# A change to a kernel

A Trainium2 kernel in Tile for eight cores. Each change is traced through the code before it is run; then its result is given, and at the end why.

## The inputs

From the reference program:

~~~python
D_MODEL = 2048
BATCH = 1
SEQ = 256
DEPTH = 1
SSM_HEAD_DIM = 64
SSM_HEADS = D_MODEL // SSM_HEAD_DIM
D_SSM = SSM_HEADS * SSM_HEAD_DIM
SSM_GROUPS = 8
HEADS_PER_GROUP = SSM_HEADS // SSM_GROUPS
D_STATE = 128
CONV_WIDTH = 4
SSD_CHUNK = 128
D_XBC = D_SSM + 2 * SSM_GROUPS * D_STATE
ATT_HEAD_DIM = 128
ATT_HEADS = D_MODEL // ATT_HEAD_DIM
D_ATT = ATT_HEADS * ATT_HEAD_DIM
DILATION_PAIRS = ((128, 1), (512, 4), (2048, 16))
ATT_BLOCK = 128
D_MIX = D_SSM + D_ATT
IN_SPLITS = (D_SSM,
             D_SSM + D_XBC,
             D_SSM + D_XBC + SSM_HEADS,
             D_SSM + D_XBC + SSM_HEADS + D_ATT,
             D_SSM + D_XBC + SSM_HEADS + 2 * D_ATT)
D_IN_PROJ = D_SSM + D_XBC + SSM_HEADS + 3 * D_ATT
D_FF = 4 * D_MODEL
EPS = 1e-6
kernel_name = "hymba_ssd_dilated_swa_sqrelu"
_drawn_inputs = setup_float32
def setup_float32(seed: int = 0) -> dict:
    key = jax.random.key(0)
    ks = jax.random.split(key, 16)
    L = DEPTH
    def gain(k, n):
        return 1.0 + 0.1 * jax.random.normal(k, (L, n), jnp.float32)
    dt0 = jnp.exp(jax.random.uniform(ks[5], (L, SSM_HEADS), jnp.float32,
                                     math.log(1e-3), math.log(1e-1)))
    dt_bias = dt0 + jnp.log(-jnp.expm1(-dt0))
    return {
        "x": jax.random.normal(ks[0], (BATCH, SEQ, D_MODEL), jnp.float32),
        "norm_mix_pre": gain(ks[1], D_MODEL),
        "w_in": jax.random.normal(ks[2], (L, D_MODEL, D_IN_PROJ), jnp.float32) * D_MODEL ** -0.5,
        "conv_w": jax.random.normal(ks[3], (L, CONV_WIDTH, D_XBC), jnp.float32) * CONV_WIDTH ** -0.5,
        "conv_b": 0.01 * jax.random.normal(ks[4], (L, D_XBC), jnp.float32),
        "dt_bias": dt_bias,
        "a_log": jnp.log(jax.random.uniform(ks[6], (L, SSM_HEADS), jnp.float32, 1.0, 16.0)),
        "d_skip": gain(ks[7], SSM_HEADS),
        "ssm_norm_w": gain(ks[8], D_SSM),
        "w_out": jax.random.normal(ks[9], (L, D_MIX, D_MODEL), jnp.float32) * D_MIX ** -0.5,
        "norm_mix_post": gain(ks[10], D_MODEL),
        "norm_mlp_pre": gain(ks[11], D_MODEL),
        "w_up": jax.random.normal(ks[12], (L, D_MODEL, D_FF), jnp.float32) * D_MODEL ** -0.5,
        "w_down": jax.random.normal(ks[13], (L, D_FF, D_MODEL), jnp.float32) * D_FF ** -0.5,
        "norm_mlp_post": gain(ks[14], D_MODEL),
    }
def setup_float32(seed=0):
    import zlib
    import numpy as np
    out = dict(_drawn_inputs(seed))
    spreads = {}
    factors = {'conv_b': 5.587}
    for name, (base, spread) in spreads.items():
        noise = np.random.default_rng([zlib.crc32(name.encode()), seed]).standard_normal(out[name].shape)
        drawn = base * np.exp(spread * noise) if base else spread * noise
        out[name] = __import__('jax').numpy.asarray(drawn.astype(out[name].dtype))
    for name, factor in factors.items():
        out[name] = (out[name] * factor).astype(out[name].dtype)
    return out
def setup_inputs():
    return {k: jnp.asarray(v).astype(jnp.bfloat16) for k, v in setup_float32(0).items()}
~~~

## The kernel

This version passes the check below. Parts that the changes do not touch are left out, as marked.

~~~python
import numpy as np
import ml_dtypes
import concourse.bass as bass
from concourse import mybir
F32 = mybir.dt.float32
BF = mybir.dt.bfloat16
A = mybir.ActivationFunctionType
O = mybir.AluOpType
AX = mybir.AxisListType
G8 = [list(range(8))]
EPS = 1e-6
D = 2048
# ... lines 13 to 26 left out
def _tables():
    bf = ml_dtypes.bfloat16
    ident = np.eye(128, dtype=np.float32)
# ... lines 30 to 32 left out
    upper = (f >= p).astype(np.float32)
    def bias(dist):
# ... lines 35 to 45 left out
    tab = np.concatenate(
        [ssm_mask.astype(bf), upper.astype(bf), ohi, dhi, olo, dlo], axis=1
    )
    return ident.astype(bf), np.ascontiguousarray(tab)
def kernel(tc, ins, outs):
    nc = tc.nc
    pe, act, dve, pool, sp = nc.tensor, nc.scalar, nc.vector, nc.gpsimd, nc.sync
    pid = sp.partition_id()
# ... lines 54 to 56 left out
    ident_d = nc.inline_tensor(ident_np, name="ident_tab")
    tab_d = nc.inline_tensor(tab_np, name="mask_tab")
    def dep(a, b):
        tc.add_manual_dep(
            a.ins,
            b.ins.name,
# ... lines 63 to 65 left out
    with tc.sbuf_pool(name="sb", bufs=1) as sb, tc.psum_pool(name="ps", bufs=1) as psp:
        def S(shape, dt, name, tag=None):
            return sb.tile(shape, dt, name=name, tag=tag or name)
        def P(shape, dt, name, tag, bufs):
            return psp.tile(shape, dt, name=name, tag=tag, bufs=bufs)
        xt = [S([128, D], BF, f"xt{h}") for h in range(2)]
        ident = S([128, 128], BF, "ident")
        tab = S([128, 768], BF, "tab")
# ... lines 74 to 82 stand in the diff
        pool.dma_start(out=rowsB[0:8, :], in_=cw[:, bass.ds(pidg * 256, 256)].rearrange("k (t p) -> k t p", p=128))
        pool.dma_start(out=rowsB[8:12, :], in_=cw[:, bass.ds(pidg * 128 + 2048, 128)])
        pool.dma_start(out=rowsB[12:16, :], in_=cw[:, bass.ds(pidg * 128 + 3072, 128)])
        pool.dma_start(out=rowsB[16:18, :], in_=cb[bass.ds(pidg * 256, 256)].rearrange("(t p) -> t p", p=128))
        pool.dma_start(out=rowsB[18:19, :], in_=ins["conv_b"][0:1, bass.ds(pidg * 128 + 2048, 128)])
        pool.dma_start(out=rowsB[19:20, :], in_=ins["conv_b"][0:1, bass.ds(pidg * 128 + 3072, 128)])
        pool.dma_start(out=rowsB[20:22, :], in_=ins["ssm_norm_w"][0].rearrange("(t p) -> t p", p=128))
        dtb = S([128, 4], BF, "dtb")
        alog = S([128, 4], BF, "alog")
        dsk = S([128, 4], BF, "dsk")
        pool.dma_start(out=dtb[:], in_=ins["dt_bias"][0:1, :].broadcast_to([128, 4]))
        pool.dma_start(out=alog[:], in_=ins["a_log"][0:1, :].broadcast_to([128, 4]))
        pool.dma_start(out=dsk[:], in_=ins["d_skip"][0:1, :].broadcast_to([128, 4]))
        act.dma_start(out=tab[:], in_=tab_d[:])
        wpost = S([128, 256], BF, "wpost")
# ... lines 98 to 101 left out
        def wdma(out, in_, depth=4):
            d = sp.dma_start(out=out, in_=in_)
            if len(paced) >= depth:
                dep(d, paced[-depth])
# ... lines 106 to 112 stand in the diff
        wq = S([128, 16, 256], BF, "wq", tag="wq2")
        wv = S([128, 16, 256], BF, "wv", tag="wq3")
        def wload(tile, col, width, off=0, halves=2):
            n = 16 // halves
            for i in range(halves):
# ... lines 118 to 128 stand in the diff
        wod = ins["w_out"][0].rearrange("(t p) c -> p t c", p=128)
        for i in range(4):
            wdma(wo[i // 2][:, i % 2 * 8:(i % 2 + 1) * 8, :], wod[:, i * 8:(i + 1) * 8, :])
        for h in range(2):
            wdma(xs_loc[:, h, :], x[h * 128:(h + 1) * 128, bass.ds(pid * 256, 256)])
# ... lines 134 to 143 stand in the diff
            w = S([128, 16, 256], BF, f"wd{q}", tag=f"wq{4 + q}")
            for i in range(4):
                wdma(w[:, i * 4:(i + 1) * 4, :], wdd[:, q * 16 + i * 4:q * 16 + (i + 1) * 4, :], depth=3)
            wd.append(w)
        yS_s = [S([128, 256], BF, f"yS_s{h}") for h in range(2)]
        yA_s = [S([128, 256], BF, f"yA_s{h}") for h in range(2)]
        mx_s = [S([128, 264], BF, f"mx_s{h}") for h in range(2)]
        hs_s = [S([128, 256], BF, f"hs_s{h}") for h in range(2)]
        hd_s = [[S([128, 512], BF, f"hd_s{h}{j}") for j in range(2)] for h in range(2)]
        ff_s = [S([128, 264], BF, f"ff_s{h}") for h in range(2)]
        yS_g = [S([128, 8, 256], BF, f"yS_g{h}", tag=f"gx{h}") for h in range(2)]
# ... lines 155 to 163 stand in the diff
                inc = cc.remote_dma_broadcast_einops(d, src[:], remote_sem=sem, repeat="R p f -> S p R f")
                cc.wait_inc(sem, inc, acquire=[d])
            ones = S([128, 128], F32, "ones")
# ... lines 167 to 176 stand in the diff
                m = S([128, 1], F32, name + "m")
                y = S([128, 1], F32, name + "y")
                t = S([128, 1], F32, name + "t")
                dve.tensor_scalar(out=v[:], in0=in_, scalar1=scale, scalar2=EPS, op0=O.mult, op1=O.add)
                dve.tensor_scalar(out=t[:].bitcast(I32), in0=v[:].bitcast(I32), scalar1=1, scalar2=None,
                                  op0=O.logical_shift_right)
                dve.tensor_scalar(out=y[:].bitcast(I32), in0=t[:].bitcast(I32), scalar1=-1, scalar2=0x5F3759DF,
                                  op0=O.mult, op1=O.add)
                dve.tensor_scalar(out=m[:], in0=v[:], scalar1=-0.5, scalar2=None, op0=O.mult)
                for n in range(3):
                    dve.tensor_scalar(out=t[:], in0=y[:], scalar1=y[:], scalar2=m[:], op0=O.mult, op1=O.mult)
                    dve.tensor_scalar(out=out if n == 2 else y[:], in0=t[:], scalar1=1.5, scalar2=y[:], op0=O.add, op1=O.mult)
            def rsqrt_pool(out, in_, scale, name):
                v = S([128, in_.shape[1]], F32, name + "v")
                dve.tensor_scalar(out=v[:], in0=in_, scalar1=scale, scalar2=EPS, op0=O.mult, op1=O.add)
                pool.tensor_tensor(out=out, in0=v[:], in1=mh[:, 0:in_.shape[1]], op=O.pow)
            uT = S([128, 16, 256], BF, "uT")
            xrT = S([128, 16, 256], BF, "xrT")
            xw2T = xrT
            ssx = S([128, 2], F32, "ssx")
            junkb = S([128, D], BF, "junkb", tag="tmpb")
            junk = S([128, 512], BF, "junk")
# ... lines 199 to 204 stand in the diff
                        c = (p * 8 + k) * 128
                        pe.transpose(px[:, k, :], xt[h][:, c:c + 128], ident[:])
                    if (h, p) == (1, 0):
                        for k in range(8):
                            act.activation(out=uT[:, k, hsl], in_=px[:, k, :], func=A.Copy, scale=vT[:, k:k + 1])
                    else:
                        dve.tensor_tensor(
                            out=uT[:, p * 8:(p + 1) * 8, hsl], in0=px[:],
                            in1=vT[:, p * 8:(p + 1) * 8].unsqueeze(2).broadcast_to([128, 8, 128]), op=O.mult)
                    xps.append((h, p, px))
                act.activation(out=junkb[:], in_=xt[h][:], func=A.Square, accum_out=ssx[:, h:h + 1])
            for h, p, px in xps:
                act.copy(out=xrT[:, p * 8:(p + 1) * 8, h * 128:(h + 1) * 128], in_=px[:])
            rstd = S([128, 2], F32, "rstd")
            rsqrt_pool(rstd[:], ssx[:], 1.0 / D, "rstd")
            hrstd = S([128, 2], F32, "hrstd")
            dve.tensor_scalar(out=hrstd[:], in0=rstd[:], scalar1=0.5, scalar2=None, op0=O.mult)
            vT2 = S([128, 22], F32, "vT2")
            cwT = S([128, 20], F32, "cwT")
            rbc = S([128, 256], F32, "rbc")
            rbq = S([128, 256], F32, "rbq")
            dgf = [S([128, 128], F32, f"dgf{h}") for h in range(2)]
            for h in range(2):
                dve.tensor_scalar(out=dgf[h][:], in0=ident[:], scalar1=rstd[:, h:h + 1], scalar2=None, op0=O.mult)
            def scales():
                prb = P([128, 256], F32, "prb", "a", 4)
                for h in range(2):
                    pe.matmul(prb[:, h * 128:(h + 1) * 128], lhsT=ones[:], rhs=dgf[h][:], start=True, stop=True)
                dve.tensor_copy(out=rbc[:], in_=prb[:])
                dve.tensor_scalar(out=rbq[:], in0=rbc[:], scalar1=128.0 ** -0.5, scalar2=None, op0=O.mult)
                pr2 = P([128, 8, 128], BF, "pr2", "a", 4)
                pe.transpose(pr2[:, 0, 0:22], rowsB[:], ident[0:22, 0:22])
                dve.tensor_copy(out=vT2[:], in_=pr2[:, 0, 0:22])
                dve.tensor_scalar(out=cwT[:], in0=vT2[:, 0:20], scalar1=0.5, scalar2=None, op0=O.mult)
# ... lines 239 to 255 stand in the diff
                acc = S([128, 256], F32, f"acc{ct}", tag=f"acc{ct % 2}")
                act.activation(out=acc[:], in_=pj[:, 0:256], func=A.Identity, scale=cwT[:, wi[0]:wi[0] + 1],
                               bias=cwT[:, bi:bi + 1])
                for k in range(1, 4):
                    dve.scalar_tensor_tensor(out=acc[:], in0=pj[:, k:k + 256], scalar=cwT[:, wi[k]:wi[k] + 1],
# ... lines 261 to 291 stand in the diff
                                     op0=O.max, op1=O.add)
            da = S([128, 2, 4], F32, "da")
            dve.scalar_tensor_tensor(out=da[:], in0=dtv[:], scalar=-1.0,
                                     in1=aneg[:].unsqueeze(1).broadcast_to([128, 2, 4]), op0=O.mult, op1=O.mult)
            dah = S([128, 2, 4], BF, "dah")
# ... lines 297 to 313 stand in the diff
                pe.matmul(pacs[:, h, :], lhsT=upper, rhs=dal[:, h, :], start=False, stop=True)
            nacs = S([128, 2, 4], F32, "nacs")
# ... lines 316 to 324 stand in the diff
                for r in range(4):
                    pe.matmul(pR[:, r, :], lhsT=dah[:, h, r:r + 1].broadcast_to([128, 128]), rhs=upper, start=True, stop=False)
                    pe.matmul(pR[:, r, :], lhsT=dal[:, h, r:r + 1].broadcast_to([128, 128]), rhs=upper, start=False, stop=False)
                    pe.matmul(pR[:, r, :], lhsT=ident[:], rhs=smask, start=False, stop=True)
# ... lines 329 to 363 stand in the diff
                for r in range(4):
                    pe.matmul(py[:, r * 64:(r + 1) * 64], lhsT=MTs[h][:, r, :], rhs=xdts[h][:, r * 64:(r + 1) * 64],
                              start=False, stop=(r == 3))
                yg = S([128, 256], BF, f"yg{h}")
                if h == 0:
                    dve.tensor_tensor(out=yg[:], in0=py[:], in1=g[h][:], op=O.mult)
# ... lines 370 to 376 stand in the diff
                    dve.tensor_tensor(out=yg[:], in0=ysum[:], in1=g[h][:], op=O.mult)
                act.activation(out=junk[:, 0:256], in_=yg[:], func=A.Square, accum_out=s2[:, h:h + 1])
                r2g = S([128, 1], F32, f"r2g{h}")
# ... lines 380 to 511 stand in the diff
                inc = cc2.remote_dma_broadcast_einops(d, src[:], remote_sem=sem, repeat="R p f -> S p R f")
                cc2.wait_inc(sem, inc, acquire=[d])
            for h in range(2):
                bcast2(hs_g[h], hs_s[h])
            def final(h):
                F = S([128, 1], F32, f"F{h}")
                dve.tensor_reduce(out=F[:], in_=ff_g[h][:, :, 256:258], axis=AX.XY, op=O.add)
                rr = r2[h]
                dve.tensor_scalar(out=F[:], in0=F[:], scalar1=rr[:, 2:3], scalar2=None, op0=O.mult)
                rs = S([128, 1], F32, f"rs{h}")
                rsqrt_pool(rs[:], F[:], 1.0 / D, f"rs{h}")
                dve.tensor_tensor(out=rs[:], in0=rs[:], in1=rr[:, 1:2], op=O.mult)
                o = S([128, 8, 256], BF, f"o{h}", tag=f"xt{h}")
                for q in range(2):
                    rsl = slice(q * 4, (q + 1) * 4)
                    if q == 0:
                        dve.tensor_scalar(out=o[:, rsl, :], in0=ff_g[h][:, rsl, 0:256], scalar1=rs[:], scalar2=None, op0=O.mult)
                    else:
                        act.activation(out=o[:, rsl, :], in_=ff_g[h][:, rsl, 0:256], func=A.Copy, scale=rs[:])
                    dve.tensor_tensor(out=o[:, rsl, :], in0=o[:, rsl, :], in1=hs_g[h][:, rsl, :], op=O.add)
                    sp.dma_start(out=outs[0][0, h * 128:(h + 1) * 128, q * 1024:(q + 1) * 1024],
                                 in_=o[:, rsl, :].rearrange("p a b -> p (a b)"))
            for h in range(2):
# ... lines 535 to 545 left out
                st = S([128, 1], F32, f"stf{h}")
# ... lines 547 to 553 left out
~~~

## The check

Each version is built for the chip and then run in the instruction-level simulator with its race detector on. The run must end, and the outputs must be finite and agree with the reference within bounds. A version can fail by a data race, a semaphore race, a deadlock, NaN or inf, wrong values, a read of memory that it has not written, or a refusal by the build. The simulator fills memory that was never written with NaN and refuses most reads of bytes that still belong to an earlier tile. Tile gives a tile its slot at its first write; tiles of one tag take their slots in the order in which the code first writes them, while other ready work may be reordered; a deadlock over slots is found when the kernel is built. The race detector takes semaphore waits and drains, with what follows from them, as order. Queue order serves between TensorE's matmuls and transposes, except in the row-tile case below; on another engine it does not order a compute instruction's write after an earlier compute instruction's read, whatever the distance. It also counts as data races, when nothing orders them, two engines on one PSUM bank and 32-partition quadrant, reads included; two matmuls from different row tiles of one tiling mode into one bank and quadrant; and two Pool instructions in which different Q7 cores both read or both write the same 16 partitions, the cores being counted from each operand's start partition. A wait on an engine's compute instruction covers its earlier compute instructions. Most reads of SBUF or PSUM bytes last written under another tensor's name are refused, padding included.

## Change 1, to the kernel above

~~~diff
--- before.py
+++ after.py
@@ -74,9 +74,9 @@
         rowsA = S([32, 128], BF, "rowsA")
         rowsB = S([22, 128], BF, "rowsB")
         x = ins["x"][0]
-        sp.dma_start(out=ident[:], in_=ident_d[:])
         act.dma_start(out=rowsA[0:16, :], in_=ins["norm_mix_pre"][0].rearrange("(t p) -> t p", p=128))
         sp.dma_start(out=xt[0][:], in_=x[0:128, :])
+        sp.dma_start(out=ident[:], in_=ident_d[:])
         sp.dma_start(out=xt[1][:], in_=x[128:256, :])
         act.dma_start(out=rowsA[16:32, :], in_=ins["norm_mlp_pre"][0].rearrange("(t p) -> t p", p=128))
         cw, cb = ins["conv_w"][0], ins["conv_b"][0]
@@ -106,7 +106,8 @@
             paced.append(d)
             return d
         win = ins["w_in"][0].rearrange("(t p) c -> p t c", p=128)
-        wz = S([128, 16, 260], BF, "wz", tag="wq4")
+        wz = S([128, 16, 256], BF, "wz", tag="wq4")
+        wdt = S([128, 16, 4], BF, "wdt")
         wxs = S([128, 16, 256], BF, "wxs", tag="wq0")
         wBC = S([128, 16, 256], BF, "wBC", tag="wq5")
         wk = S([128, 16, 256], BF, "wk", tag="wq1")
@@ -118,11 +119,11 @@
                 wdma(tile[:, i * n:(i + 1) * n, off:off + width],
                      win[:, i * n:(i + 1) * n, bass.ds(pid * width + col, width)])
         wload(wxs, 2048, 256)
+        wload(wk, 8224, 256)
+        wload(wdt, 6144, 4, halves=1)
         wload(wBC, 4096, 128)
         wload(wBC, 5120, 128, off=128)
         wload(wz, 0, 256)
-        wload(wz, 6144, 4, off=256, halves=1)
-        wload(wk, 8224, 256)
         wload(wq, 6176, 256)
         wload(wv, 10272, 256)
         wo = [S([128, 16, 256], BF, f"wo{i}", tag=f"wq{6 + i}") for i in range(2)]
@@ -134,10 +135,11 @@
         sp.dma_start(out=wpost[:], in_=ins["norm_mix_post"][0:1, :].broadcast_to([128, 256]))
         sp.dma_start(out=wmlp_r[:], in_=ins["norm_mlp_pre"][0:1, bass.ds(pid * 256, 256)].broadcast_to([128, 256]))
         sp.dma_start(out=wpost2[:], in_=ins["norm_mlp_post"][0:1, :].broadcast_to([128, 256]))
-        wu = [S([128, 4, 1024], BF, f"wu{i}", tag=f"wq{i}") for i in range(4)]
+        wu = [S([128, 16, 256], BF, f"wu{i}", tag=f"wq{i}") for i in range(4)]
         wud = ins["w_up"][0].rearrange("(t p) c -> p t c", p=128)
         for i in range(16):
-            wdma(wu[i // 4][:, i % 4:i % 4 + 1, :], wud[:, i:i + 1, :], depth=3)
+            wdma(wu[i // 4][:, i % 4 * 4:(i % 4 + 1) * 4, :],
+                 wud[:, i % 4 * 4:(i % 4 + 1) * 4, i // 4 * 256:(i // 4 + 1) * 256], depth=3)
         wdd = ins["w_down"][0].rearrange("(t p) c -> p t c", p=128)
         wd = []
         for q in range(4):
@@ -155,9 +157,12 @@
         yA_g = [S([128, 8, 264], BF, f"yA_g{h}", tag=f"gx{2 + h}") for h in range(2)]
         mx_g = [S([128, 8, 264], BF, f"mx_g{h}") for h in range(2)]
         hd_g = [[S([128, 8, 512], BF, f"hd_g{h}{j}") for j in range(2)] for h in range(2)]
-        allg = yS_g + yA_g + mx_g + hd_g[0] + hd_g[1]
+        sq_s = [S([128, 8], BF, f"sq_s{h}") for h in range(2)]
+        sq_g = [S([128, 8, 8], BF, f"sq_g{h}") for h in range(2)]
+        allg = yS_g + yA_g + sq_g + mx_g + hd_g[0] + hd_g[1]
         slot = {id(t): i for i, t in enumerate(allg)}
-        with tc.collective(replica_groups=G8, shared_outs=[t[:] for t in allg], sems=len(allg)) as cc:
+        with tc.collective(replica_groups=G8, shared_outs=[t[:] for t in allg], sems=len(allg)) as cc, \
+                tc.manual_schedule(engines={mybir.EngineType.PE}):
             def bcast(dst, src):
                 sem = cc.sems[slot[id(dst)]]
                 d = dst[:, :, 0:src.shape[1]]
@@ -167,10 +172,14 @@
             dve.memset(ones[:], 1.0)
             mh = S([128, 2], F32, "mh")
             pool.memset(mh[:], -0.5)
+            onesb = S([128, 512], BF, "onesb")
+            dve.memset(onesb[:], 0.0)
+            def warm(n, name):
+                pw = P([128, 512], F32, name, "b", 4)
+                for i in range(n):
+                    pe.matmul(pw[:], lhsT=onesb[:, 0:128], rhs=onesb[:], start=True, stop=True)
+            warm(7, "warm0")
             vT = S([128, 32], F32, "vT")
-            pr = P([128, 8, 128], BF, "pr", "a", 4)
-            pe.transpose(pr[:, 0, 0:32], rowsA[:], ident[0:32, 0:32])
-            dve.tensor_copy(out=vT[:], in_=pr[:, 0, 0:32])
             I32 = mybir.dt.int32
             def rsqrt_dve(out, in_, scale, name):
                 v = S([128, 1], F32, name + "v")
@@ -199,6 +208,10 @@
             xps = []
             for h in range(2):
                 hsl = slice(h * 128, (h + 1) * 128)
+                if h == 1:
+                    pr = P([128, 8, 128], BF, "pr", "b", 4)
+                    pe.transpose(pr[:, 0, 0:32], rowsA[:], ident[0:32, 0:32])
+                    dve.tensor_copy(out=vT[:], in_=pr[:, 0, 0:32])
                 for p in range(2):
                     px = P([128, 8, 128], BF, f"px{h}{p}", "a", 4)
                     for k in range(8):
@@ -239,17 +252,21 @@
                 for q in range(4):
                     pool.tensor_tensor(out=xw2T[:, q * 4:(q + 1) * 4, :], in0=xrT[:, q * 4:(q + 1) * 4, :],
                                        in1=vT[:, 16 + q * 4:20 + q * 4].unsqueeze(2).broadcast_to([128, 4, 256]), op=O.mult)
-            def proj_T(w, c0, name):
-                ps = P([128, 256], F32, name, "b", 4)
-                for k in range(16):
+            smask, upper = tab[:, 0:128], tab[:, 128:256]
+            ahi, alo = tab[:, 256:512], tab[:, 512:768]
+            v4 = lambda t: t[:].rearrange("p (r c) -> p r c", r=4)
+            def mmT(ps, w, c0, ks):
+                for k in ks:
                     pe.matmul(ps[:], lhsT=w[:, k, c0:c0 + 128], rhs=uT[:, k, :], start=(k == 0), stop=(k == 15))
-                return ps
-            sT = []
-            for ct, (w, c0, wi, bi) in enumerate([(wxs, 0, [0, 2, 4, 6], 16), (wxs, 128, [1, 3, 5, 7], 17),
-                                                  (wBC, 0, [8, 9, 10, 11], 18), (wBC, 128, [12, 13, 14, 15], 19)]):
-                ps = proj_T(w, c0, f"pxbc{ct}")
-                if ct == 0:
-                    scales()
+            def mmR(ps, w, h, ks):
+                for k in ks:
+                    pe.matmul(ps[:], lhsT=uT[:, k, h * 128:(h + 1) * 128], rhs=w[:, k, :], start=(k == 0), stop=(k == 15))
+            lo8, hi8 = range(8), range(8, 16)
+            pb = lambda name: P([128, 256], F32, name, "b", 4)
+            sT = [S([128, 256], BF, f"sT{ct}") for ct in range(4)]
+            wis = [[0, 2, 4, 6], [1, 3, 5, 7], [8, 9, 10, 11], [12, 13, 14, 15]]
+            def conv(ct, ps):
+                wi, bi = wis[ct], 16 + ct
                 pj = S([128, 259], BF, f"pj{ct}")
                 dve.memset(pj[:, 0:3], 0.0)
                 dve.tensor_tensor(out=pj[:, 3:259], in0=ps[:], in1=rbc[:], op=O.mult)
@@ -261,31 +278,40 @@
                                              in1=acc[:], op0=O.mult, op1=O.add)
                 th = S([128, 256], F32, f"th{ct}", tag=f"th{ct % 2}")
                 act.activation(out=th[:], in_=acc[:], func=A.Tanh)
-                st = S([128, 256], BF, f"sT{ct}")
-                dve.scalar_tensor_tensor(out=st[:], in0=th[:], scalar=1.0, in1=acc[:], op0=O.add, op1=O.mult)
-                sT.append(st)
-            BT, CT = sT[2], sT[3]
+                dve.scalar_tensor_tensor(out=sT[ct][:], in0=th[:], scalar=1.0, in1=acc[:], op0=O.add, op1=O.mult)
+            p0, p1 = pb("pxs0"), pb("pxs1")
+            mmT(p0, wxs, 0, lo8)
+            mmT(p1, wxs, 128, lo8)
+            mmT(p0, wxs, 0, hi8)
+            scales()
+            mmT(p1, wxs, 128, hi8)
+            conv(0, p0)
+            conv(1, p1)
+            kT, qT = [], []
+            def evac_qk(ps, lst, bc, nm):
+                t = S([128, 256], BF, nm)
+                dve.tensor_tensor(out=t[:], in0=ps[:], in1=bc[:], op=O.mult)
+                lst.append(t)
+            p0, p1 = pb("pk0"), pb("pk1")
+            mmT(p0, wk, 0, lo8)
+            mmT(p1, wk, 128, lo8)
+            mmT(p0, wk, 0, hi8)
+            evac_qk(p0, kT, rbc, "kT0")
+            pdt = P([128, 2, 4], F32, "pdt", "a", 4)
+            for h in range(2):
+                mmR(pdt[:, h, :], wdt, h, range(16))
+            mmT(p1, wk, 128, hi8)
+            evac_qk(p1, kT, rbc, "kT1")
             dtr = S([128, 2, 4], F32, "dtr")
-            g = []
-            for h in range(2):
-                pz = P([128, 260], F32, f"pz{h}", "b", 4)
-                for k in range(16):
-                    pe.matmul(pz[:], lhsT=uT[:, k, h * 128:(h + 1) * 128], rhs=wz[:, k, :], start=(k == 0), stop=(k == 15))
-                dve.scalar_tensor_tensor(out=dtr[:, h, :], in0=pz[:, 256:260], scalar=rstd[:, h:h + 1], in1=dtb[:],
+            for h in range(2):
+                dve.scalar_tensor_tensor(out=dtr[:, h, :], in0=pdt[:, h, :], scalar=rstd[:, h:h + 1], in1=dtb[:],
                                          op0=O.mult, op1=O.add)
-                tz = S([128, 256], F32, f"tz{h}", tag=f"th{h}")
-                zh = S([128, 256], F32, f"zh{h}", tag=f"acc{h}")
-                act.activation(out=tz[:], in_=pz[:, 0:256], func=A.Tanh, scale=hrstd[:, h:h + 1])
-                dve.tensor_scalar(out=zh[:], in0=pz[:, 0:256], scalar1=hrstd[:, h:h + 1], scalar2=None, op0=O.mult)
-                gg = S([128, 256], F32, f"g{h}")
-                dve.scalar_tensor_tensor(out=gg[:], in0=tz[:], scalar=1.0, in1=zh[:], op0=O.add, op1=O.mult)
-                g.append(gg)
             dta_ = S([128, 8], F32, "dta_")
             dtv = S([128, 2, 4], F32, "dtv")
             dtf = dtr[:].rearrange("p h r -> p (h r)")
             aneg = S([128, 4], F32, "aneg")
             act.activation(out=aneg[:], in_=alog[:], func=A.Exp)
-            act.activation(out=dta_[:], in_=dtf, func=A.Abs)
+            dve.scalar_tensor_tensor(out=dta_[:], in0=dtf, scalar=-1.0, in1=dtf, op0=O.mult, op1=O.max)
             act.activation(out=dta_[:], in_=dta_[:], func=A.Exp, scale=-1.0)
             act.activation(out=dta_[:], in_=dta_[:], func=A.Ln, bias=1.0)
             dve.scalar_tensor_tensor(out=dtv[:].rearrange("p h r -> p (h r)"), in0=dtf, scalar=0.0, in1=dta_[:],
@@ -297,17 +323,10 @@
             dal = S([128, 2, 4], BF, "dal")
             dve.tensor_copy(out=dah[:], in_=da[:])
             dve.tensor_tensor(out=dal[:], in0=da[:], in1=dah[:], op=O.subtract)
-            smask, upper = tab[:, 0:128], tab[:, 128:256]
-            ahi, alo = tab[:, 256:512], tab[:, 512:768]
-            kT, qT = [], []
-            def proj_qk(w, lst, bc, nm):
-                for hd in range(2):
-                    ps = proj_T(w, hd * 128, f"p{nm}{hd}")
-                    t = S([128, 256], BF, f"{nm}{hd}")
-                    dve.tensor_tensor(out=t[:], in0=ps[:], in1=bc[:], op=O.mult)
-                    lst.append(t)
-            v4 = lambda t: t[:].rearrange("p (r c) -> p r c", r=4)
-            proj_qk(wk, kT, rbc, "kT")
+            BT, CT = sT[2], sT[3]
+            p0 = pb("pB")
+            mmT(p0, wBC, 0, range(16))
+            conv(2, p0)
             pacs = P([128, 2, 4], F32, "pacs", "a", 4)
             for h in range(2):
                 pe.matmul(pacs[:, h, :], lhsT=upper, rhs=dah[:, h, :], start=True, stop=False)
@@ -316,9 +335,7 @@
             eacs = S([128, 2, 4], F32, "eacs")
             dve.tensor_scalar(out=nacs[:], in0=pacs[:], scalar1=-1.0, scalar2=None, op0=O.mult)
             act.activation(out=eacs[:], in_=nacs[:], func=A.Exp, scale=-1.0)
-            s2 = S([128, 2], F32, "s2")
-            prev = S([128, 256], BF, "prev")
-            decs, MTs, xdts, xsds = [], [], [], []
+            decs, xss, xdts, xsds = [], [], [], []
             for h in range(2):
                 hs = slice(h * 128, (h + 1) * 128)
                 pR = P([128, 4, 128], F32, f"pR{h}", "a", 4)
@@ -329,35 +346,56 @@
                 dec = S([128, 4, 128], BF, f"dec{h}")
                 for r in range(4):
                     act.activation(out=dec[:, r, :], in_=pR[:, r, :], func=A.Exp, bias=nacs[:, h, r:r + 1])
-                ptr = P([128, 3, 128], BF, f"ptr{h}", "a", 4)
+                decs.append(dec)
+                ptr = P([128, 2, 128], BF, f"ptr{h}", "a", 4)
                 pe.transpose(ptr[:, 0, :], sT[0][:, hs], ident[:])
                 pe.transpose(ptr[:, 1, :], sT[1][:, hs], ident[:])
-                if h == 0:
-                    pe.transpose(ptr[:, 2, :], BT[:, hs], ident[:])
                 xs = S([128, 256], BF, f"xs{h}")
-                act.copy(out=xs[:], in_=ptr[:, 0:2, :].rearrange("p a b -> p (a b)"))
-                if h == 0:
-                    Bt = S([128, 128], BF, "Bt")
-                    act.copy(out=Bt[:], in_=ptr[:, 2, :])
-                pcb = P([128, 128], F32, f"pcb{h}", "a", 4)
-                pe.matmul(pcb[:], lhsT=BT[:, hs], rhs=CT[:, hs], start=True, stop=True)
-                MT = S([128, 4, 128], BF, f"MT{h}")
-                dve.tensor_tensor(out=MT[:], in0=dec[:], in1=pcb[:].unsqueeze(1).broadcast_to([128, 4, 128]), op=O.mult)
+                act.copy(out=xs[:], in_=ptr[:].rearrange("p a b -> p (a b)"))
                 xdt = S([128, 256], BF, f"xdt{h}")
                 dve.tensor_tensor(out=v4(xdt), in0=v4(xs), in1=dtv[:, h, :].unsqueeze(2).broadcast_to([128, 4, 64]), op=O.mult)
                 xsd = S([128, 256], BF, f"xsd{h}")
                 dve.tensor_tensor(out=v4(xsd), in0=v4(xs), in1=dsk[:].unsqueeze(2).broadcast_to([128, 4, 64]), op=O.mult)
-                if h == 0:
-                    xw = S([128, 256], BF, "xw")
-                    dve.tensor_tensor(out=v4(xw), in0=v4(xdt), in1=dec[:, :, 127:128].broadcast_to([128, 4, 64]), op=O.mult)
-                    pst = P([128, 256], F32, "pst", "a", 4)
-                    pe.matmul(pst[:], lhsT=Bt[:], rhs=xw[:], start=True, stop=True)
-                    act.copy(out=prev[:], in_=pst[:])
-                MTs.append(MT)
                 xdts.append(xdt)
                 xsds.append(xsd)
-            proj_qk(wq, qT, rbq, "qT")
-            for h in range(2):
+            xw = S([128, 256], BF, "xw")
+            dve.tensor_tensor(out=v4(xw), in0=v4(xdts[0]), in1=decs[0][:, :, 127:128].broadcast_to([128, 4, 64]), op=O.mult)
+            p0 = pb("pC")
+            mmT(p0, wBC, 128, range(16))
+            conv(3, p0)
+            pz = [pb("pz0"), pb("pz1")]
+            mmR(pz[0], wz, 0, lo8)
+            mmR(pz[1], wz, 1, lo8)
+            pbt = P([128, 128], BF, "pbt", "a", 4)
+            pe.transpose(pbt[:], BT[:, 0:128], ident[:])
+            Bt = S([128, 128], BF, "Bt")
+            act.copy(out=Bt[:], in_=pbt[:])
+            MTs = []
+            for h in range(2):
+                hs = slice(h * 128, (h + 1) * 128)
+                pcb = P([128, 128], F32, f"pcb{h}", "a", 4)
+                pe.matmul(pcb[:], lhsT=BT[:, hs], rhs=CT[:, hs], start=True, stop=True)
+                MT = S([128, 4, 128], BF, f"MT{h}")
+                dve.tensor_tensor(out=MT[:], in0=decs[h][:], in1=pcb[:].unsqueeze(1).broadcast_to([128, 4, 128]), op=O.mult)
+                MTs.append(MT)
+            mmR(pz[0], wz, 0, hi8)
+            prev = S([128, 256], BF, "prev")
+            pst = P([128, 256], F32, "pst", "a", 4)
+            pe.matmul(pst[:], lhsT=Bt[:], rhs=xw[:], start=True, stop=True)
+            act.copy(out=prev[:], in_=pst[:])
+            mmR(pz[1], wz, 1, hi8)
+            g = []
+            for h in range(2):
+                tz = S([128, 256], F32, f"tz{h}", tag=f"th{h}")
+                zh = S([128, 256], F32, f"zh{h}", tag=f"acc{h}")
+                act.activation(out=tz[:], in_=pz[h][:], func=A.Tanh, scale=hrstd[:, h:h + 1])
+                dve.tensor_scalar(out=zh[:], in0=pz[h][:], scalar1=hrstd[:, h:h + 1], scalar2=None, op0=O.mult)
+                gg = S([128, 256], F32, f"g{h}")
+                dve.scalar_tensor_tensor(out=gg[:], in0=tz[:], scalar=1.0, in1=zh[:], op0=O.add, op1=O.mult)
+                g.append(gg)
+            s2 = S([128, 2], F32, "s2")
+            ygns = []
+            def ssm_out(h):
                 hs = slice(h * 128, (h + 1) * 128)
                 py = P([128, 256], F32, f"py{h}", "a", 4)
                 pe.matmul(py[:], lhsT=ident[:], rhs=xsds[h][:], start=True, stop=False)
@@ -370,7 +408,7 @@
                 else:
                     pyo = P([128, 256], F32, "pyo", "a", 4)
                     pe.matmul(pyo[:], lhsT=CT[:, hs], rhs=prev[:], start=True, stop=True)
-                    ysum = S([128, 256], F32, "ysum", tag="th0")
+                    ysum = S([128, 256], F32, "ysum")
                     dve.tensor_tensor(out=v4(ysum), in0=pyo[:].rearrange("p (r c) -> p r c", r=4),
                                       in1=eacs[:, h, :].unsqueeze(2).broadcast_to([128, 4, 64]), op=O.mult)
                     dve.tensor_tensor(out=ysum[:], in0=ysum[:], in1=py[:], op=O.add)
@@ -380,132 +418,203 @@
                 rsqrt_pool(r2g[:], s2[:, h:h + 1], 1.0 / 256, f"r2g{h}")
                 ygn = S([128, 256], BF, f"ygn{h}")
                 dve.tensor_scalar(out=ygn[:], in0=yg[:], scalar1=r2g[:], scalar2=None, op0=O.mult)
+                ygns.append(ygn)
+            def ssm_send(h):
                 pyt = P([128, 2, 128], BF, f"pyt{h}", "a", 4)
                 for ct in range(2):
-                    pe.transpose(pyt[:, ct, :], ygn[:, ct * 128:(ct + 1) * 128], ident[:])
+                    pe.transpose(pyt[:, ct, :], ygns[h][:, ct * 128:(ct + 1) * 128], ident[:])
                     act.activation(out=yS_s[h][:, ct * 128:(ct + 1) * 128], in_=pyt[:, ct, :], func=A.Copy,
                                    scale=vT2[:, 20 + ct:21 + ct])
                 bcast(yS_g[h], yS_s[h])
+            p0, p1 = pb("pq0"), pb("pq1")
+            mmT(p0, wq, 0, lo8)
+            mmT(p1, wq, 128, lo8)
+            ssm_out(0)
+            ssm_out(1)
+            mmT(p0, wq, 0, hi8)
+            evac_qk(p0, qT, rbq, "qT0")
+            mmT(p1, wq, 128, hi8)
+            evac_qk(p1, qT, rbq, "qT1")
             Pn = {}
-            for it in range(2):
+            def scores(it, hd):
                 w_ = 128 * (it + 1)
-                for hd in range(2):
-                    pS = P([128, 256], F32, f"pS{it}{hd}", "a", 4)
-                    off = 128 * (1 - it)
-                    pe.matmul(pS[:, 0:w_], lhsT=qT[hd][:, it * 128:(it + 1) * 128], rhs=kT[hd][:, 0:w_], start=True, stop=False)
-                    pe.matmul(pS[:, 0:w_], lhsT=ident[:], rhs=ahi[:, off:256], start=False, stop=False)
-                    pe.matmul(pS[:, 0:w_], lhsT=ident[:], rhs=alo[:, off:256], start=False, stop=True)
-                    nm = S([128, 1], F32, f"nm{it}{hd}")
-                    dve.reduce_max(out=nm[:], in_=pS[:, 0:w_], axis=AX.X, negate=True)
-                    pr_ = S([128, 256], BF, f"pr{it}{hd}")
-                    den = S([128, 1], F32, f"den{it}{hd}")
-                    act.activation(out=pr_[:, 0:w_], in_=pS[:, 0:w_], func=A.Exp, bias=nm[:], accum_out=den[:])
-                    rden = S([128, 1], F32, f"rden{it}{hd}")
-                    dve.reciprocal(out=rden[:], in_=den[:])
-                    pn = S([128, 256], BF, f"pn{it}{hd}")
-                    dve.tensor_scalar(out=pn[:, 0:w_], in0=pr_[:, 0:w_], scalar1=rden[:], scalar2=None, op0=O.mult)
-                    Pn[it, hd] = pn
-            vt = []
-            for h in range(2):
-                pv = P([128, 256], F32, f"pv{h}", "b", 4)
-                for k in range(16):
-                    pe.matmul(pv[:], lhsT=uT[:, k, h * 128:(h + 1) * 128], rhs=wv[:, k, :], start=(k == 0), stop=(k == 15))
-                t = S([128, 256], BF, f"vt{h}")
-                act.activation(out=t[:], in_=pv[:], func=A.Copy, scale=rstd[:, h:h + 1])
-                vt.append(t)
-                it = h
-                pyA = P([128, 2, 128], F32, f"pyA{it}", "a", 4)
+                off = 128 * (1 - it)
+                pS = P([128, 256], F32, f"pS{it}{hd}", "a", 4)
+                pe.matmul(pS[:, 0:w_], lhsT=qT[hd][:, it * 128:(it + 1) * 128], rhs=kT[hd][:, 0:w_], start=True, stop=False)
+                pe.matmul(pS[:, 0:w_], lhsT=ident[:], rhs=ahi[:, off:256], start=False, stop=False)
+                pe.matmul(pS[:, 0:w_], lhsT=ident[:], rhs=alo[:, off:256], start=False, stop=True)
+                nm = S([128, 1], F32, f"nm{it}{hd}")
+                dve.reduce_max(out=nm[:], in_=pS[:, 0:w_], axis=AX.X, negate=True)
+                pr_ = S([128, 256], BF, f"pr{it}{hd}")
+                den = S([128, 1], F32, f"den{it}{hd}")
+                act.activation(out=pr_[:, 0:w_], in_=pS[:, 0:w_], func=A.Exp, bias=nm[:], accum_out=den[:])
+                rden = S([128, 1], F32, f"rden{it}{hd}")
+                dve.reciprocal(out=rden[:], in_=den[:])
+                pn = S([128, 256], BF, f"pn{it}{hd}")
+                dve.tensor_scalar(out=pn[:, 0:w_], in0=pr_[:, 0:w_], scalar1=rden[:], scalar2=None, op0=O.mult)
+                Pn[it, hd] = pn
+            PTs = {}
+            def ptrans(it):
                 for hd in range(2):
                     pT = P([128, 2, 128], BF, f"pT{it}{hd}", "a", 4)
                     for jt in range(it + 1):
                         pe.transpose(pT[:, jt, :], Pn[it, hd][:, jt * 128:(jt + 1) * 128], ident[:])
                     PT = S([128, 2, 128], BF, f"PT{it}{hd}")
                     dve.tensor_copy(out=PT[:, 0:it + 1, :], in_=pT[:, 0:it + 1, :])
+                    PTs[it, hd] = PT
+            def att_out(it):
+                pyA = P([128, 2, 128], F32, f"pyA{it}", "a", 4)
+                for hd in range(2):
                     for jt in range(it + 1):
-                        pe.matmul(pyA[:, hd, :], lhsT=vt[jt][:, hd * 128:(hd + 1) * 128], rhs=PT[:, jt, :],
+                        pe.matmul(pyA[:, hd, :], lhsT=vt[jt][:, hd * 128:(hd + 1) * 128], rhs=PTs[it, hd][:, jt, :],
                                   start=(jt == 0), stop=(jt == it))
                 act.copy(out=yA_s[it][:], in_=pyA[:].rearrange("p a b -> p (a b)"))
                 bcast(yA_g[it], yA_s[it])
+            vt = []
+            def vevac(h, pv):
+                t = S([128, 256], BF, f"vt{h}")
+                act.activation(out=t[:], in_=pv[:], func=A.Copy, scale=rstd[:, h:h + 1])
+                vt.append(t)
+            pv = [pb("pv0"), pb("pv1")]
+            mmR(pv[0], wv, 0, range(4))
+            ssm_send(0)
+            mmR(pv[0], wv, 0, range(4, 8))
+            scores(0, 0)
+            scores(0, 1)
+            mmR(pv[0], wv, 0, range(8, 12))
+            ssm_send(1)
+            scores(1, 0)
+            scores(1, 1)
+            mmR(pv[0], wv, 0, range(12, 16))
+            vevac(0, pv[0])
+            mmR(pv[1], wv, 1, range(6))
+            ptrans(0)
+            mmR(pv[1], wv, 1, range(6, 12))
+            att_out(0)
+            ptrans(1)
+            mmR(pv[1], wv, 1, range(12, 16))
+            vevac(1, pv[1])
             wpp = S([128, 256], F32, "wpp")
             dve.tensor_tensor(out=wpp[:], in0=wpost[:], in1=wmlp_r[:], op=O.mult)
             mixw = []
-            for h in range(2):
-                pm = P([128, 256], F32, f"pm{h}", "b", 4)
-                n = 0
-                for src, base in ((yS_g[h], 0), (yA_g[h], 16)):
-                    for r in range(8):
-                        for ct in range(2):
-                            pe.matmul(pm[:], lhsT=src[:, r, ct * 128:(ct + 1) * 128], rhs=wo[base // 16][:, 2 * r + ct, :],
-                                      start=(n == 0), stop=(n == 31))
-                            n += 1
+            pm = [pb("pm0"), pb("pm1")]
+            def mix_mm(h, a_part, ns):
+                src = (yA_g if a_part else yS_g)[h]
+                for n in ns:
+                    pe.matmul(pm[h][:], lhsT=src[:, n // 2, n % 2 * 128:(n % 2 + 1) * 128], rhs=wo[a_part][:, n, :],
+                              start=(not a_part and n == 0), stop=(a_part == 1 and n == 15))
+            m2s = []
+            def mix_evac(h):
                 st = S([128, 4], F32, f"st{h}")
+                act.activation(out=junk[:, 0:256], in_=pm[h][:], func=A.Square, accum_out=st[:, 0:1])
                 m2 = S([128, 256], BF, f"m2{h}")
-                dve.tensor_tensor(out=m2[:], in0=pm[:], in1=wpp[:], op=O.mult)
+                dve.tensor_tensor(out=m2[:], in0=pm[h][:], in1=wpp[:], op=O.mult)
+                m2s.append(m2)
+                dve.tensor_copy(out=sq_s[h][:, 0:1], in_=st[:, 0:1])
+                dve.tensor_tensor(out=sq_s[h][:, 1:2], in0=st[:, 0:1], in1=sq_s[h][:, 0:1], op=O.subtract)
+                bcast(sq_g[h], sq_s[h])
                 mw = S([128, 256], BF, f"mw{h}")
-                dve.tensor_tensor(out=mw[:], in0=pm[:], in1=wpost[:], op=O.mult)
-                act.activation(out=junk[:, 0:256], in_=pm[:], func=A.Square, accum_out=st[:, 0:1])
-                act.activation(out=junk[:, 256:512], in_=mw[:], func=A.Square, accum_out=st[:, 2:3])
+                dve.tensor_tensor(out=mw[:], in0=pm[h][:], in1=wpost[:], op=O.mult)
+                mixw.append(mw)
                 jb = S([128, 256], BF, f"jb{h}")
                 dve.scalar_tensor_tensor(out=jb[:], in0=mw[:], scalar=1.0, in1=xs_loc[:, h, :], op0=O.mult, op1=O.mult,
                                          accum_out=st[:, 1:2])
-                dve.memset(st[:, 3:4], 0.0)
-                dve.tensor_copy(out=mx_s[h][:, 256:260], in_=st[:])
-                dve.tensor_tensor(out=mx_s[h][:, 260:264], in0=st[:], in1=mx_s[h][:, 256:260], op=O.subtract)
+                dve.scalar_tensor_tensor(out=jb[:], in0=mw[:], scalar=1.0, in1=mw[:], op0=O.mult, op1=O.mult,
+                                         accum_out=st[:, 2:3])
+                dve.tensor_copy(out=mx_s[h][:, 256:258], in_=st[:, 1:3])
+                dve.tensor_tensor(out=mx_s[h][:, 258:260], in0=st[:, 1:3], in1=mx_s[h][:, 256:258], op=O.subtract)
+            def mix_send(h):
                 pmt = P([128, 2, 128], BF, f"pmt{h}", "a", 4)
                 for ct in range(2):
-                    pe.transpose(pmt[:, ct, :], m2[:, ct * 128:(ct + 1) * 128], ident[:])
+                    pe.transpose(pmt[:, ct, :], m2s[h][:, ct * 128:(ct + 1) * 128], ident[:])
                 act.copy(out=mx_s[h][:, 0:256], in_=pmt[:].rearrange("p a b -> p (a b)"))
                 bcast(mx_g[h], mx_s[h])
-                mixw.append(mw)
+            for h in range(2):
+                dve.memset(sq_s[h][:], 0.0)
+                dve.memset(mx_s[h][:, 256:264], 0.0)
+            mix_mm(0, 0, range(4))
+            att_out(1)
+            mix_mm(0, 0, range(4, 16))
+            mix_mm(0, 1, range(16))
+            mix_evac(0)
+            mix_mm(1, 0, range(6))
+            mix_send(0)
+            mix_mm(1, 0, range(6, 16))
             u2T = S([128, 16, 256], BF, "u2T", tag="uT")
             r2 = []
-            for h in range(2):
+            rs_ = []
+            def qprep(h):
                 hs = slice(h * 128, (h + 1) * 128)
-                sst = S([128, 4], F32, f"sst{h}")
-                dve.tensor_reduce(out=sst[:], in_=mx_g[h][:, :, 256:264].rearrange("p r (w s) -> p s r w", w=2), axis=AX.XY, op=O.add)
+                sst = S([128, 1], F32, f"sst{h}")
+                dve.tensor_reduce(out=sst[:], in_=sq_g[h][:, :, 0:2], axis=AX.XY, op=O.add)
                 r = S([128, 1], F32, f"r{h}")
-                rsqrt_dve(r[:], sst[:, 0:1], 1.0 / D, f"r{h}")
+                rsqrt_dve(r[:], sst[:], 1.0 / D, f"r{h}")
                 dgb = S([128, 128], F32, f"dgb{h}", tag=f"dgf{h}")
-                dve.tensor_scalar(out=dgb[:], in0=ident[:], scalar1=r[:], scalar2=None, op0=O.mult)
+                q = S([128, 1], F32, f"q{h}")
+                dve.tensor_scalar(out=q[:], in0=sst[:], scalar1=1.0 / D, scalar2=EPS, op0=O.mult, op1=O.add)
+                dve.tensor_scalar(out=dgb[:], in0=ident[:], scalar1=q[:], scalar2=r[:], op0=O.mult, op1=O.mult)
                 prb2 = P([128, 128], F32, f"prb2{h}", "a", 4)
                 pe.matmul(prb2[:], lhsT=ones[:], rhs=dgb[:], start=True, stop=True)
                 rb = S([128, 128], BF, f"rb{h}")
                 act.copy(out=rb[:], in_=prb2[:])
-                tmpb = S([128, 16, 128], BF, f"tmpb{h}", tag="tmpb")
-                for q in range(4):
-                    tmp = tmpb[:, q * 4:(q + 1) * 4, :]
+                for c in range(4):
+                    xw_ = xw2T[:, c * 4:(c + 1) * 4, hs]
+                    dve.tensor_tensor(out=xw_, in0=xw_, in1=rb[:].unsqueeze(1).broadcast_to([128, 4, 128]), op=O.mult)
+                rs_.append(r)
+            def u2(h):
+                hs = slice(h * 128, (h + 1) * 128)
+                for c in range(4):
                     dve.tensor_tensor(
-                        out=tmp.rearrange("p (a b) c -> p a b c", a=2),
-                        in0=mx_g[h][:, q * 2:(q + 1) * 2, 0:256].rearrange("p a (b c) -> p a b c", b=2),
-                        in1=rb[:].unsqueeze(1).unsqueeze(1).broadcast_to([128, 2, 2, 128]), op=O.mult)
-                    dve.tensor_tensor(out=u2T[:, q * 4:(q + 1) * 4, hs], in0=tmp, in1=xw2T[:, q * 4:(q + 1) * 4, hs], op=O.add)
+                        out=u2T[:, c * 4:(c + 1) * 4, hs].rearrange("p (a b) c -> p a b c", a=2),
+                        in0=mx_g[h][:, c * 2:(c + 1) * 2, 0:256].rearrange("p a (b c) -> p a b c", b=2),
+                        in1=xw2T[:, c * 4:(c + 1) * 4, hs].rearrange("p (a b) c -> p a b c", a=2), op=O.add)
+            def hstats(h):
+                r = rs_[h]
                 hsv = hs_s[h]
                 dve.scalar_tensor_tensor(out=hsv[:], in0=mixw[h][:], scalar=r[:], in1=xs_loc[:, h, :], op0=O.mult, op1=O.add)
+                ss2 = S([128, 2], F32, f"ss2{h}")
+                dve.tensor_reduce(out=ss2[:], in_=mx_g[h][:, :, 256:260].rearrange("p r (w s) -> p s r w", w=2), axis=AX.XY, op=O.add)
                 qv = S([128, 2], F32, f"qv{h}")
-                dve.scalar_tensor_tensor(out=qv[:, 0:1], in0=sst[:, 2:3], scalar=r[:], in1=sst[:, 1:2], op0=O.mult, op1=O.add)
-                dve.tensor_tensor(out=qv[:, 0:1], in0=qv[:, 0:1], in1=sst[:, 1:2], op=O.add)
+                dve.scalar_tensor_tensor(out=qv[:, 0:1], in0=ss2[:, 1:2], scalar=r[:], in1=ss2[:, 0:1], op0=O.mult, op1=O.add)
+                dve.tensor_tensor(out=qv[:, 0:1], in0=qv[:, 0:1], in1=ss2[:, 0:1], op=O.add)
                 dve.scalar_tensor_tensor(out=qv[:, 1:2], in0=qv[:, 0:1], scalar=r[:], in1=ssx[:, h:h + 1], op0=O.mult, op1=O.add)
                 rr = S([128, 4], F32, f"rr{h}")
                 rsqrt_dve(rr[:, 0:1], qv[:, 1:2], 1.0 / D, f"rr{h}")
+                dve.tensor_tensor(out=rr[:, 0:1], in0=rr[:, 0:1], in1=r[:], op=O.mult)
                 dve.tensor_tensor(out=rr[:, 1:2], in0=rr[:, 0:1], in1=rr[:, 0:1], op=O.mult)
                 dve.tensor_tensor(out=rr[:, 2:3], in0=rr[:, 1:2], in1=rr[:, 1:2], op=O.mult)
                 r2.append(rr)
-                for j in range(2):
-                    pu = P([128, 4, 128], F32, f"pu{h}{j}", "b", 4)
-                    for f in range(4):
-                        c = (j * 4 + f) * 128
-                        for k in range(16):
-                            pe.matmul(pu[:, f, :], lhsT=wu[k // 4][:, k % 4, c:c + 128], rhs=u2T[:, k, hs], start=(k == 0), stop=(k == 15))
-                    puf = pu[:].rearrange("p a b -> p (a b)")
-                    rl = S([128, 512], BF, f"rl{h}{j}", tag=f"rl{j}")
-                    act.activation(out=rl[:], in_=puf, func=A.Relu)
-                    dve.tensor_tensor(out=hd_s[h][j][:], in0=rl[:], in1=rl[:], op=O.mult)
-                    bcast(hd_g[h][j], hd_s[h][j])
+            def wup(h, j):
+                hs = slice(h * 128, (h + 1) * 128)
+                pu = P([128, 4, 128], F32, f"pu{h}{j}", "b", 4)
+                for f in range(4):
+                    c = j * 4 + f
+                    for k in range(16):
+                        pe.matmul(pu[:, f, :], lhsT=wu[c // 2][:, k, c % 2 * 128:(c % 2 + 1) * 128], rhs=u2T[:, k, hs],
+                                  start=(k == 0), stop=(k == 15))
+                    rl = S([128, 128], BF, f"rl{h}{j}{f}", tag=f"rl{f % 2}")
+                    act.activation(out=rl[:], in_=pu[:, f, :], func=A.Relu)
+                    dve.tensor_tensor(out=hd_s[h][j][:, f * 128:(f + 1) * 128], in0=rl[:], in1=rl[:], op=O.mult)
+                bcast(hd_g[h][j], hd_s[h][j])
+            qprep(0)
+            mix_mm(1, 1, range(16))
+            u2(0)
+            mix_evac(1)
+            mix_send(1)
+            hstats(0)
+            wup(0, 0)
+            qprep(1)
+            u2(1)
+            hstats(1)
+            wup(0, 1)
+            wup(1, 0)
+            wup(1, 1)
         hs_g = [S([128, 8, 256], BF, f"hs_g{h}", tag=f"gx{h}") for h in range(2)]
         ff_g = [S([128, 8, 264], BF, f"ff_g{h}", tag=f"gx{2 + h}") for h in range(2)]
         fin = hs_g + ff_g
         slot2 = {id(t): i for i, t in enumerate(fin)}
-        with tc.collective(replica_groups=G8, shared_outs=[t[:] for t in fin], sems=len(fin)) as cc2:
+        with tc.collective(replica_groups=G8, shared_outs=[t[:] for t in fin], sems=len(fin)) as cc2, \
+                tc.manual_schedule(engines={mybir.EngineType.PE}):
             def bcast2(dst, src):
                 sem = cc2.sems[slot2[id(dst)]]
                 d = dst[:, :, 0:src.shape[1]]
~~~

### Trace

1. The hunks, in order.
- The `ident` load moves behind `xt[0]` on the SP queue.
- `wz` shrinks to 256 columns; `wdt` [128,16,4] is a new tile under its own tag.
- The loads are reordered: wxs, wk, wdt, wBC, wz, wq, wv.
- `wu` becomes [128,16,256] per tile and is loaded in 16 blocks.
- `sq_s`/`sq_g` are added, `sq_g` also to `allg`, and the collective also gets a manual schedule for PE.
- `onesb` and `warm0` (PSUM tag "b") are added. The `pr` transpose that fills `vT` leaves its old place and goes inside the `h` loop under `if h == 1`, tag "b".
- The projections are split into `mmT`/`mmR` pieces over pairs of tag "b" banks; `conv` and `evac_qk` become functions; dt gets its own bank `pdt`.
- The SSM part, scores, V projection and mix are interleaved; `ysum` gets its own tag.
- The mix statistics are split over `sq_s` and `mx_s`; `qprep`, `u2`, `hstats` and `wup` replace the old loop.
- The second collective gets the same manual schedule.

2. Loads. `ident` is still written by one DMA before any transpose in the code, and Tile tracks that dependency. `wdt`: `wload(wdt, 6144, 4, halves=1)` gives n = 16, one DMA to `wdt[:, 0:16, 0:4]`, from column `pid * 4 + 6144`. The old call read the same columns. `wz` receives columns 0 to 256 and `mmR` reads all 256. These close.

3. `wu`. Trip i=0 writes `wu[0][:, 0:4, :]` from rows 0:4, columns 0:256. Trip i=6 writes `wu[1][:, 8:12, :]` from rows 8:12, columns 256:512. Trip i=15 writes `wu[3][:, 12:16, :]`, columns 768:1024. `wup` with j=1, f=3 has c=7 and reads `wu[3][:, k, 128:256]`, global column 896. The old code read columns (j*4+f)*128 = 896 too. Same bytes.

4. `warm(7, "warm0")`: seven matmuls of [128,128] by [128,512] into one full 2 KiB bank. `dve.memset(onesb[:], 0.0)` comes earlier in the code, so the operands are written. Every matmul has start=True, and nothing reads `pw`. Closed.

5. `vT`. Before the change, `pr`, its transpose and `dve.tensor_copy(out=vT[:], in_=pr[:, 0, 0:32])` stood directly after `vT = S(...)`, ahead of the `xps` loop. The diff deletes these three lines there. Who writes `vT` now, and before which first read? The only printed write is the new one, under `if h == 1:` at the top of the loop body.

6. The loop by hand. Trip h=0: `hsl` is 0:128 and the `if h == 1` block is skipped. p=0: eight transposes fill `px00`. The test `(h, p) == (1, 0)` is false, so the else branch issues `dve.tensor_tensor(out=uT[:, 0:8, 0:128], in0=px[:], in1=vT[:, 0:8]...)`. That reads 8 of the 32 columns of `vT`, and no instruction has written any of them. p=1 does the same with `vT[:, 8:16]`. Trip h=1 then issues the transpose of `rowsA` and the copy into `vT`; p=0 uses ACT with `vT[:, k:k + 1]`, p=1 uses DVE, both after the write.

7. Can scheduling save the read in step 6? Dependencies follow the order of the code: a read traced before a write makes the later write wait for the read, not the reverse. The manual schedule names only PE. Swapping them would break a write-after-read edge. Does another tile leave data there? `vT` has its own tag, so its slot has no earlier owner, and a slot comes only at the first write, which lies behind this read. Under that name no byte exists at h=0. The read is of never-written memory, on every schedule and every core.

8. What such data would do further on: `uT[:, 0:16, 0:128]` feeds `mmT(p0, wxs, 0, lo8)` and every other projection, so a NaN fill would spread. The offending access comes before that.

9. Tag "b" slots under PE order. Sequence in the first collective: warm0, pr, pxs0, pxs1, pk0, pk1, pB, pC, pz0, pz1, pq0, pq1, pv0, pv1, pm0, pm1, pu00, pu01, pu10, pu11. With four slots pk0 waits for warm0, pB for `conv(0, p0)`, pq0 for `conv(2, p0)`, pv0 for the gate reads of pz0, pm0 for `evac_qk` of pq0, and pu00 for `vevac(0, ...)`. Every release depends on PE work issued earlier. No cycle.

10. Bank sharing. In `wup` ACT reads `pu[:, f, :]` while PE next writes f+1 in the same bank. Tile serialises two engines on one bank within a tensor. The Trainium skill's page "PSUM — Partial Sum Buffer" says `first_mm` clears bits, not data, so the finished f columns survive the next start. `pdt` runs its h=0 group to stop before h=1 starts. Closed.

11. Statistics. `sq_s` is zeroed, then columns 0 and 1 are written, then sent; `qprep` reads `sq_g[:, :, 0:2]`. `mx_s[:, 256:264]` is zeroed, 256:260 filled, and 0:256 copied before the send. In `qprep`, `ident*q*r` equals sqrt(q), scaling the residual; `rr[:, 0:1]` is then multiplied by `r`, and `final` uses its square and fourth power. With u2 scaled by 1/r, squared-ReLU gives 1/r², so the extra r is consistent. Closed.

12. Weighing. The places in steps 2 to 4 and 9 to 11 close. Step 6 does not: DVE multiplies by `vT` at h=0 while its only write is at h=1, on every schedule. The run is expected to be refused at that read; reporting as NaN or a build refusal is less likely.

Verdict before the run: it reads memory that it has not written, or goes out of bounds (chance of passing: 3 in 100).

### Result

The version read memory that it had not written, or went out of bounds.

~~~text
concourse.bass_interp.WorkerFailure: Worker process crashed during simulation: 1 (exit code 1), 2 (exit code 1), 3 (exit code 1), 4 (exit code 1), 5 (exit code 1), 6 (exit code 1), 7 (exit code 1), 8 (exit code 1)
Worker 1 raised RuntimeError: Attempt to read data for sbuf tensor vT_254 (id: 67) accessed memory that's uninitialized
(The other workers' errors are in this exception's `raised`, and on stderr.)
~~~

## Trying a fix

Steps 6 and 7 found this fault: `vT_254` in worker 1's message is `vT`, uninitialized when the `h == 0` multiply reads it. The guard `if h == 1:` set it off. The fill must precede that read; trip 0 supplies it and keeps the bank under tag "b".

~~~diff
--- before.py
+++ after.py
@@ -209,5 +209,5 @@
             for h in range(2):
                 hsl = slice(h * 128, (h + 1) * 128)
-                if h == 1:
+                if h == 0:
                     pr = P([128, 8, 128], BF, "pr", "b", 4)
                     pe.transpose(pr[:, 0, 0:32], rowsA[:], ident[0:32, 0:32])
~~~

With `h == 0` the transpose of `rowsA` and the copy write all 32 columns of `vT` before any multiply. The tag "b" order stays `warm0`, `pr`, `pxs0`, and `pr` needs only the two `rowsA` loads and `ident`, so no slot cycle arises. No space is added. The remaining risk is a second fault in the reordered mix, statistics or left-out lines that this early stop hid; the printed arithmetic closes. Chance of passing: 86 in 100.

The patched version passed the check.

The run confirms that filling `vT` on trip 0 ends the refusal and that no second fault stops the simulator; the patched version was not run on a chip. The patch cures the fault, since the gains are now written before every multiply that reads them. It gives up the deferral of this transpose behind the transposes of `xt[0]`, which now follow it in the manual PE order. A place after the `px00` transposes, before the first multiply, would keep part of that.

## Why change 1 failed

The deciding rule comes from the check: a DVE read of SBUF memory that was never written is refused. Tile's dependencies follow code order, so a write that stands later in the code cannot supply an earlier read. Before the change, the copy into `vT` stood ahead of the `xps` loop and so ahead of every multiply.

On a chip (not run) the code itself shows harm: the first 128 rows of tokens would be scaled by leftover SBUF contents, and every projection reads `uT`.

The trace in hindsight. Steps 5 to 7 decided it and hold.

Recounted: the `wu` blocks for i=0, 6 and 15, column 896 for c=7, and the order of the tag "b" tiles agree with the code.

Step 9's finding of no cycle is borne out by the failing version itself: a deadlock over slots is found when the kernel is built, and this version got as far as the simulator. Steps 10 and 11 were left open by the failing run, which stopped at `vT`. The patched version keeps those lines and passes the check, which bears them out for the simulator only. The trace named no second fault, and the passing run showed none.

To carry over. When an initialising write is moved inside a loop under a condition on the loop index, run by hand every trip up to the one on which the condition first holds, and list every read of that tile that comes before the write in code order.
